# A change to a kernel

A Trainium2 kernel in raw Bass. Each change is traced through the code before it is run; then its result is given, and at the end why.

## The inputs

From the reference program:

~~~python
D_MODEL = 1024
BATCH = 1
SEQ = 512
DEPTH = 2
D_FF = 4 * D_MODEL
EPS = 1e-6
NEG_BIG = -1e30
M_HEADS = 4
M_DIM = D_MODEL // 16
M_WIDTH = M_HEADS * M_DIM
M_CONV = 4
M_CHUNK = 128
A_HEADS = 4
A_DIM = D_MODEL // 16
A_WIDTH = A_HEADS * 2 * A_DIM
ROT_DIM = A_DIM // 4
ROPE_THETA = 500000.0
Q_BLOCK = 128
H_HEADS = 4
H_DK = D_MODEL // 16
H_DV = D_MODEL // 16
H_WIDTH = H_HEADS * H_DV
H_CHUNK = 64
D_MIX = M_WIDTH + A_WIDTH + H_WIDTH
M_COLS = 4 * M_WIDTH + 2 * M_HEADS
A_COLS = 3 * A_WIDTH
H_COLS = 4 * H_WIDTH
D_IN = M_COLS + A_COLS + H_COLS
N_A_LAYERS = DEPTH // 2
N_B_LAYERS = DEPTH - N_A_LAYERS
D_FF_2 = ((8 * D_MODEL // 3 + 255) // 256) * 256
N_FFN_PER_LAYER = 2
POOL_WINDOWS = (2, 4, 8, 16)
POOL_GROUPS = len(POOL_WINDOWS)
POOL_GROUP_DIM = D_MODEL // POOL_GROUPS
ATTN_GROUPS = ((128, 1), (512, 4), (2048, 16))
N_ATTN_GROUPS = len(ATTN_GROUPS)
HEAD_DIM = 64
HEADS_PER_GROUP = D_MODEL // (2 * HEAD_DIM)
O_WIDTH = HEADS_PER_GROUP * HEAD_DIM
def setup_inputs(seed=0):
    out = dict(first_inputs(seed))
    for name, value in second_inputs(seed + 1).items():
        if name != "x":
            out[name + "_2"] = value
    return out
def setup_inputs(seed=0):
    import zlib
    import numpy as np
    out = dict(_drawn_inputs(seed))
    spreads = {}
    factors = {'mlstm_norm_g': 22.603,
     'diff_q_norm_g': 4.649,
     'diff_k_norm_g': 4.394,
     'diff_subln_g': 4.06,
     'hgrn_lb_param': 2.904,
     'hgrn_norm_g': 24.03,
     'kv_norm_gain_2': 61.357,
     'norm2_g': 2.84,
     'pool_scale_2': 23.56,
     'norm_gain_2': 4.376}
    for name, (base, spread) in spreads.items():
        noise = np.random.default_rng([zlib.crc32(name.encode()), seed]).standard_normal(out[name].shape)
        drawn = base * np.exp(spread * noise) if base else spread * noise
        out[name] = __import__('jax').numpy.asarray(drawn.astype(out[name].dtype))
    for name, factor in factors.items():
        out[name] = (out[name] * factor).astype(out[name].dtype)
    return out
~~~

## The kernel

This version passes the check below. Parts that the changes do not touch are left out, as marked.

~~~python
import math
from collections import namedtuple
import numpy as np
import concourse.bass as bass
from concourse import mybir
F32 = mybir.dt.float32
F32R = mybir.dt.float32r
BF16 = mybir.dt.bfloat16
U8 = mybir.dt.uint8
I32 = mybir.dt.int32
ALU = mybir.AluOpType
ACT = mybir.ActivationFunctionType
AX = mybir.AxisListType
P = 128
# ... lines 15 to 17 left out
KC = D // P
HD = 64
# ... lines 20 to 24 left out
OW = 8 * HD
# ... lines 26 to 29 left out
SLOT = 2048
# ... lines 31 to 41 left out
def constants():
# ... lines 43 to 45 left out
    c[:, C_BLOCK] = (k // HD) == (q // HD)
# ... lines 47 to 50 left out
    for m, half, width in ((C_ROT_A, 8, 16), (C_ROT_B, 32, 64)):
        for p in range(P):
            r = p % HD
# ... lines 54 to 57 left out
    for j in range(8):
        for p in range(P):
            c[p, C_IND, 16 * j + 2 * j + p // HD] = 1
    sel = np.zeros((16, 8, P), np.float32)
    for j in range(8):
        sel[2 * j, j, :HD] = 1
        sel[2 * j + 1, j, HD:] = 1
    half = 8
    inv_a = (np.float32(500000.0) ** (-np.arange(half, dtype=np.float32) / np.float32(half))).astype(np.float32)
    inv_b = (np.float32(10000.0) ** (-np.arange(0, HD, 2, dtype=np.float32) / np.float32(HD))).astype(np.float32)
# ... lines 68 to 71 left out
    turned = p % HD < 2 * half
# ... lines 73 to 81 left out
BASE = 16512
TILE = T * 4
RING_AT = BASE
X_AT = RING_AT + 6 * SLOT * 4
# ... lines 86 to 90 left out
Phase = namedtuple("Phase", "name first count nk tiles evac norm")
def phases():
    out, first = {}, 0
    def add(name, count, nk, tiles, evac, norm=False):
        nonlocal first
        out[name] = Phase(name, first, count, nk, tiles, evac, norm)
# ... lines 97 to 121 left out
PHASES = phases()
UNITS = [ph for ph in PHASES.values() for _ in range(ph.count)]
def words(ph):
    return ph.nk * (ph.tiles * P if ph.tiles else HD)
class Signal:
    def __init__(self, nc, name, values):
        self.handle, self.n, self.name, self.values = nc.alloc_semaphore(name), 0, name, values
    def tick(self, *event, by=1):
        self.n += by
        if event:
            self.values[(self.name, event)] = self.n
        return self.handle
# ... lines 134 to 143 left out
    def wait_ge(self, signal, value):
        if self.counting:
            return
        if self.through.get(signal.name, 0) < value:
            self.through[signal.name] = value
            self.e.wait_ge(signal.handle, value)
def weave(*streams):
    streams = list(streams)
    while streams:
        for s in list(streams):
            for _ in range(s[1]):
# ... lines 155 to 158 left out
def every(n, steps):
    for i, _ in enumerate(steps):
        if i % n == n - 1:
            yield
def run(steps):
    for _ in steps:
# ... lines 165 to 171 left out
SPLIT_GAIN = {"out0": R_NORM2, "out1": R_NORM2 + KC, "down01": R_NORM1 + KC, "down11": R_GAIN2}
ORDER = {"out0": (0, 1, 6, 7, 3, 2, 5, 4), "out1": (0, 1, 6, 7, 3, 2, 5, 4)}
POOL_SUMS = (0,)
class Kernel:
# ... lines 176 to 184 stand in the diff
        self.scr = at("scr", [P, 2 * KC, T], F32, offset=XH_AT)
        self.u = at("u", [P, U_TILES, T], F32, offset=BIG_AT)
        self.mh = at("mh", [P, KC, T], F32R, offset=BIG_AT + 28 * TILE)
        self.ml = at("ml", [P, KC, T], F32R, offset=BIG_AT + 36 * TILE)
        self.spare = at("spare", [P, 2 * KC, T], F32, offset=BIG_AT + 28 * TILE)
        self.ah = at("ah", [P, 16, T], F32R, offset=BIG_AT)
        self.al = at("al", [P, 16, T], F32R, offset=BIG_AT + 16 * TILE)
        self.al2 = at("al2", [P, 12, T], F32R, offset=BIG_AT + 12 * TILE)
        self.f_own = at("f", [P, KC, T], F32, offset=BIG_AT + 26 * TILE)
        self.qkv = at("qkv", [P, 36, T], F32, offset=BIG_AT)
        self.oh = at("oh", [P, 4, T], F32R, offset=BIG_AT + 36 * TILE)
        self.ol = at("ol", [P, 4, T], F32R, offset=BIG_AT + 40 * TILE)
# ... lines 197 to 207 left out
        self.freq = self.keep("freq", [P, 1], F32)
        self.gate_b = self.keep("gate_b", [4, 4], F32)
        self.lb = self.keep("lb", [P, 8], F32)
        self.tiny = self.keep("tiny", [P, 64], F32)
# ... lines 212 to 218 stand in the diff
        self.norm_pe, self.norm_v, self.norm_a = self.new_signal("norm_product"), self.new_signal("norm_vector"), self.new_signal("norm_root")
        self.start_pe, self.start_v = self.new_signal("start_turned"), self.new_signal("start_vector")
        self.counts, self.spilled = self.new_signal("counts_landed"), self.new_signal("spilled")
        self.reloaded = [self.new_signal(f"reloaded{j}") for j in range(6)]
        self.out_pe, self.out_a, self.stored = self.new_signal("out_turned"), self.new_signal("out_copied"), self.new_signal("stored")
        self.m_pe, self.m_v, self.m_a = self.new_signal("mlstm_product"), self.new_signal("mlstm_vector"), self.new_signal("mlstm_curve")
        self.h_pe, self.h_v, self.h_a = self.new_signal("hgrn_product"), self.new_signal("hgrn_vector"), self.new_signal("hgrn_curve")
        self.d_pe, self.d_v, self.d_a = self.new_signal("diff_product"), self.new_signal("diff_vector"), self.new_signal("diff_curve")
        self.d_landed = self.new_signal("diff_tables_landed")
        self.dh_pe, self.dh_v, self.dh_a = [[self.new_signal(f"heads{n}_{what}") for n in range(2)] for what in ("product", "vector", "curve")]
        self.b_pe, self.b_v, self.b_a = [[self.new_signal(f"dilated{n}_{what}") for n in range(2)] for what in ("product", "vector", "curve")]
        self.r_landed, self.r_v, self.r_a = self.new_signal("positions_landed"), self.new_signal("rotary_vector"), self.new_signal("rotary_curve")
        self.w_pe, self.w_v, self.w_a = self.new_signal("weight_product"), self.new_signal("weight_vector"), self.new_signal("weight_curve")
    def new_signal(self, name):
        self.signals.append(Signal(self.nc, name, self.values))
        return self.signals[-1]
    def keep(self, name, shape, dtype):
        size = math.prod(shape[1:]) * {U8: 1, BF16: 2}.get(dtype, 4)
        t = self.nc.alloc_sbuf_tensor_at(name, shape, dtype, offset=self.small)
# ... lines 238 to 271 left out
    def halves(self, weights, nk, w, row, col):
        h = nk // 2
# ... lines 274 to 278 left out
    def sources(self, ph, j):
# ... lines 280 to 288 left out
        if name.startswith("down"):
            return self.halves(d["w_down"][int(name[4])], ph.nk, P, int(name[5]) * F1_GROUPS[0] * P, j * P)
        if name.startswith("back"):
            l, i = divmod("abcd".index(name[4]), 2)
            return self.halves(d["ffn_w_down_2"][l, i], ph.nk, P, int(name[5]) * F2_GROUPS[0] * P, j * P)
        if name == "pool_group":
            return self.halves(d["pool_w_group_2"][0][j], 2, 2 * P, 0, 0)
        table = {"pool_in": d["pool_w_in_2"][0], "pool_out": d["pool_w_out_2"][0], "k": d["w_k_2"], "v": d["w_v_2"],
# ... lines 297 to 306 stand in the diff
                src = self.dram["w_in"][l][:, GATES + 4 * s:GATES + 4 * s + 4].rearrange("(k p) n -> p k n", p=P)
                dst = raw[:, 0:KC * HD].rearrange("p (k n) -> p k n", n=HD)[:, :, 32 * s:32 * s + 4]
                sp.e.dma_start(dst, src).then_inc(self.raw_landed[slot].tick(u, by=16), 16)
        elif ph.evac == "swiglu":
            l, i = divmod("abcd".index(ph.name[6]), 2)
            col = (int(ph.name[7]) * F2_GROUPS[0] + j) * P
            for s, w in enumerate(("ffn_w_gate_2", "ffn_w_up_2")):
                src = self.dram[w][l, i].rearrange("(k p) n -> p k n", p=P)[:, :, col:col + P]
                dst = raw[:].rearrange("p (k s n) -> p k s n", s=2, n=P)[:, :, s, :]
                sp.e.dma_start(dst, src).then_inc(self.raw_landed[slot].tick(u, by=16), 16)
        else:
            for at, h, w, src in self.sources(ph, j):
# ... lines 319 to 337 stand in the diff
        pe = self.pe
        if name.startswith("out"):
            l = int(name[3])
            if k < 2:
                pe.wait_ge(self.m_v, self.m_v["mixed", l, k])
            elif k < 6:
# ... lines 344 to 350 left out
            pe.wait_ge(self.w_v, self.w_v["o", k])
        elif self.part_v[name, k]:
            pe.wait_ge(self.part_v, self.part_v[name, k])
    def pe_dense(self, name):
# ... lines 355 to 361 stand in the diff
            if name.startswith("out") and j < 2:
                l = int(name[3])
                pe.wait_ge(self.h_v, self.h_v["mixed", l, 1])
                if j == 1:
                    pe.wait_ge(self.dh_v[0], self.dh_v[0]["mixed", l, 2])
            if name == "o" and j < 2:
# ... lines 368 to 374 stand in the diff
                    pe.e.matmul(bank[0:HD, :], hi[:, cut], self.xl[:, k, :], start=False, stop=False)
                    last = pe.e.matmul(bank[0:HD, :], lo[:, cut], self.xh[:, k, :], start=False, stop=k == KC - 1)
                last.then_inc(self.tile_done.tick(u), 1)
                yield
                self.unit = u + 1
                continue
            fresh = j == 0 or name == "pool_group"
            chunks = [(t, k) for k in ks for t in range(ph.tiles)] if fresh else [(t, k) for t in range(ph.tiles) for k in ks]
            w, count = ph.tiles * P, 0
            for t, k in chunks:
# ... lines 385 to 391 stand in the diff
                last = pe.e.matmul(bank, lo[:, at:at + P], xh, start=False, stop=k == ks[-1])
                if k == ks[-1]:
                    last.then_inc(self.tile_done.tick(u, t), 1)
                    if t == ph.tiles - 1:
                        self.tile_done.tick(u, by=0)
                count += 1
                if ph.norm and name != "q" and j == 1 and count == 4:
                    self.pe_spread()
                yield
            if j == 0 and ph.norm:
# ... lines 402 to 408 left out
    def pe_sum(self):
# ... lines 410 to 414 left out
        if n:
            pe.wait_ge(self.norm_v, self.norm_v["rs", n - 1])
# ... lines 417 to 419 left out
    def pe_spread(self):
        pe, n, spread = self.pe, self.norms, self.bank[7]
        pe.wait_ge(self.norm_v, self.norm_v["diagonal", n])
# ... lines 423 to 426 left out
    def dve_norm(self):
        v, n, t = self.v, self.norms, self.tiny
        v.wait_ge(self.norm_pe, self.norm_pe["sum", n])
        v.e.tensor_scalar(t[:, 0:4], self.bank[6][:, 0:4], 1.0 / D, EPS, ALU.mult, ALU.add).then_inc(self.norm_v.tick("mean", n), 1)
        v.wait_ge(self.norm_a, self.norm_a["root", n])
        v.e.reciprocal(t[:, 8:12], t[:, 4:8]).then_inc(self.norm_v.tick(), 1)
        v.wait_ge(self.norm_v, self.norm_v.n)
        for b in range(NB):
            last = v.e.tensor_scalar(self.ta[0][:, b * P:b * P + P], self.c(C_IDENT), t[:, 8 + b:9 + b], None, ALU.mult)
        last.then_inc(self.norm_v.tick("diagonal", n), 1)
        v.wait_ge(self.norm_pe, self.norm_pe["spread", n])
        v.e.tensor_copy(self.rs[:], self.bank[7][:]).then_inc(self.norm_v.tick("rs", n), 1)
        self.norms += 1
    def dve_rs(self):
        self.v.wait_ge(self.norm_v, self.norm_v["rs", self.norms - 1])
# ... lines 442 to 447 left out
    def dve_dense(self, name):
        ph = PHASES[name]
        tiles = max(1, ph.tiles)
        if ph.evac in ("residual_last", "f_last", "f_add_last"):
            self.dve_clear()
        for j in range(ph.count):
            u = ph.first + j
            for _ in range(ph.nk * ph.tiles if ph.tiles else 1):
# ... lines 456 to 461 stand in the diff
                self.dve_tile(ph, j, t, self.bank[2 * (u % 2) + t], read)
            self.tile_read.tick(u, by=0)
            self.unit = u + 1
    def dve_tile(self, ph, j, t, bank, read):
        v, name, evac, u = self.v, ph.name, ph.evac, ph.first + j
        jj, key = j * ph.tiles + t, (u, t)
# ... lines 468 to 478 left out
        elif evac in ("residual", "residual_last"):
            x = self.x[:, jj, :]
            v.e.tensor_tensor(x, bank[:], x, ALU.add).then_inc(read, 1)
            if evac == "residual_last":
                self.dve_square(key, jj)
                v.wait_ge(self.part_a, self.part_a["hi", u, t])
                v.e.scalar_tensor_tensor(self.xl[:, jj, :], x, self.gain(SPLIT_GAIN[name], jj), self.xh[:, jj, :].bitcast(F32),
                                         ALU.mult, ALU.subtract).then_inc(self.part_v.tick(CONSUMER[name], jj), 1)
        elif evac == "relu":
            self.dve_rs()
            v.e.scalar_tensor_tensor(self.ta[t][:], bank[:], 0.0, self.rs[:], ALU.max, ALU.mult).then_inc(read, 1)
            v.wait_ge(self.part_a, self.part_a["hi", u, t])
            v.e.tensor_tensor(self.al[:, jj, :], self.tb[t][:], self.ah[:, jj, :].bitcast(F32),
                              ALU.subtract).then_inc(self.part_v.tick(CONSUMER[name], jj), 1)
        elif evac == "swiglu":
# ... lines 494 to 498 left out
            if t == 1:
# ... lines 500 to 503 left out
                v.wait_ge(self.part_a, self.part_a["hi", u])
                v.e.tensor_tensor(self.al2[:, j, :], r[:], self.ah[:, j, :].bitcast(F32),
                                  ALU.subtract).then_inc(self.part_v.tick(CONSUMER[name], j), 1)
        elif evac == "grouped":
            if j:
                v.wait_ge(self.part_a, self.part_a["hi", u - 1, t])
                v.wait_ge(self.part_v, self.part_v[CONSUMER[name], jj - 2])
            v.e.tensor_scalar(self.ta[t][:], bank[:], self.gain(R_POOL, jj), None, ALU.mult).then_inc(read, 1)
            v.wait_ge(self.part_a, self.part_a["hi", u, t])
            v.wait_ge(self.tile_read, self.tile_read[u, t])
            v.e.tensor_tensor(self.xl[:, jj, :], self.ta[t][:], self.xh[:, jj, :].bitcast(F32),
                              ALU.subtract).then_inc(self.part_v.tick(CONSUMER[name], jj), 1)
# ... lines 516 to 523 left out
    def dve_square(self, key, jj):
# ... lines 525 to 529 left out
        if jj == KC - 1:
            self.part_v.tick("sum", self.norms, by=0)
    def dve_pooled(self, ph, j, t):
# ... lines 533 to 536 left out
        if j:
            v.wait_ge(self.part_a, self.part_a["hi", u - 1, t])
# ... lines 539 to 552 left out
        v.e.tensor_tensor(dst, dst, own, ALU.subtract).then_inc(self.part_v.tick("window", u, t), 1)
        v.wait_ge(self.part_v, self.part_v.n)
        v.wait_ge(self.part_a, self.part_a["hi", u, t])
        v.e.tensor_tensor(self.ml[:, 2 * j + t, :], dst, self.mh[:, 2 * j + t, :].bitcast(F32),
                          ALU.subtract).then_inc(self.part_v.tick("pool_group", 2 * j + t), 1)
    def act_norm(self):
        a, n = self.a, self.norms
        a.wait_ge(self.norm_v, self.norm_v["mean", n])
        a.e.activation(self.tiny[:, 4:8], self.tiny[:, 0:4], ACT.Sqrt).then_inc(self.norm_a.tick("root", n), 1)
        self.norms += 1
    def act_dense(self, name):
# ... lines 564 to 575 stand in the diff
    def act_tile(self, ph, j, t):
        a, name, evac, u = self.a, ph.name, ph.evac, ph.first + j
        jj = j * ph.tiles + t
        if evac == "residual_last":
# ... lines 580 to 582 left out
            a.e.activation(self.xh[:, jj, :], x, ACT.Copy, scale=self.gain(SPLIT_GAIN[name], jj)).then_inc(self.part_a.tick("hi", u, t), 1)
# ... lines 584 to 586 left out
        elif evac == "relu":
# ... lines 588 to 592 left out
            a.e.activation(self.ah[:, jj, :], self.tb[t][:], ACT.Copy).then_inc(self.part_a.tick("hi", u, t), 1)
        elif evac == "swiglu":
# ... lines 595 to 599 left out
            else:
                a.wait_ge(self.part_v, self.part_v["gated", u])
                a.e.activation(self.ah[:, j, :], self.ta[1][:], ACT.Copy).then_inc(self.part_a.tick("hi", u), 1)
        elif evac == "pooled":
            n = len(bin(POOL_WINDOWS[j])) - 3
            a.wait_ge(self.part_v, self.part_v["window", u, t])
            a.e.activation(self.mh[:, 2 * j + t, :], self.u[:, 8 + 2 * t + n % 2, :], ACT.Copy).then_inc(self.part_a.tick("hi", u, t), 1)
        elif evac == "grouped":
            a.wait_ge(self.tile_read, self.tile_read[u, t])
            a.e.activation(self.xh[:, jj, :], self.ta[t][:], ACT.Copy).then_inc(self.part_a.tick("hi", u, t), 1)
        elif evac in ("keys", "values") and t == 0 and u > PHASES["k"].first:
            self.act_spill(2 * (u - 1 - PHASES["k"].first))
        elif evac == "queries" and t == 0:
            for tile in (2 * j, 12 + 2 * j):
                a.e.dma_start(self.qkv[:, 12 + tile:14 + tile, :],
                              self.dram["kv"][tile:tile + 2].rearrange("j p t -> p j t")).then_inc(self.reloaded[j].tick("all", by=16), 16)
        elif evac == "queries" and (j, t) == (0, 1):
            self.act_rotary()
    def act_square(self, src, u, t, jj):
        a = self.a
        if jj:
            a.wait_ge(self.part_v, self.part_v[("added", u, t - 1) if t else ("added", u - 1, UNITS[u - 1].tiles - 1)])
        a.e.activation(self.tb[1][:], src, ACT.Square).then_inc(self.part_a.tick("square", u, t), 1)
    def act_spill(self, tile):
        a = self.a
        a.wait_ge(self.tile_read, self.tile_read[PHASES["k"].first + tile // 2])
        a.e.dma_start(self.dram["kv"][tile:tile + 2].rearrange("j p t -> p j t"),
                      self.qkv[:, tile:tile + 2, :]).then_inc(self.spilled.tick("all", by=16), 16)
    def dve_post_norm(self, gain, next_gain, consumer):
# ... lines 629 to 640 left out
        if next_gain is not None:
            self.dve_low(n, KC - 1, next_gain, consumer)
            self.dve_add_square(n, KC - 1)
            self.part_v.tick("sum", n + 1, by=0)
# ... lines 645 to 652 left out
    def dve_low(self, n, j, gain, consumer):
        v = self.v
        v.wait_ge(self.part_v, self.part_v["x", n, j])
        v.wait_ge(self.part_a, self.part_a["x hi", n, j])
        v.e.scalar_tensor_tensor(self.xl[:, j, :], self.x[:, j, :], self.gain(gain, j), self.xh[:, j, :].bitcast(F32),
                                 ALU.mult, ALU.subtract).then_inc(self.part_v.tick(consumer, j), 1)
    def act_post_norm(self, gain, next_gain):
        a, n = self.a, self.norms
        self.act_norm()
        for j in range(KC):
# ... lines 663 to 666 left out
            a.e.activation(self.xh[:, j, :], x, ACT.Copy, scale=self.gain(next_gain, j)).then_inc(self.part_a.tick("x hi", n, j), 1)
# ... lines 668 to 673 left out
    def sp_start(self):
        sp, d = self.sp, self.dram
        rows = self.u[:, 26, 0:2 * P].rearrange("p (a n) -> p a n", a=2)
        def load(dst, src):
            sp.e.dma_start(dst, src).then_inc(self.parameters.tick("all", by=16), 16)
# ... lines 679 to 684 left out
        for at, src in ((R_NORM1, long(d["norm1_g"])), (R_NORM2, long(d["norm2_g"])),
                        (R_GAIN2, d["norm_gain_2"].rearrange("l g (c p) -> (l g c) p", p=P))):
            load(rows[at:at + src.shape[0], 0, :], src)
        for at, src in ((R_KV, d["kv_norm_gain_2"].rearrange("(c p) -> c p", p=P)), (R_POOL, long(d["pool_scale_2"])),
                        (R_CONV, d["mlstm_conv_w"].rearrange("l k (c p) -> (l k c) p", p=P)),
                        (R_LB, long(d["hgrn_lb_param"])), (R_SUB, d["diff_subln_g"])):
            load(rows[at - P:at - P + src.shape[0], 1, :], src)
        for at, name in ((R_MN, "mlstm_norm_g"), (R_QN, "diff_q_norm_g"), (R_KN, "diff_k_norm_g"), (R_HN, "hgrn_norm_g")):
            for h in range(2):
                load(rows[at - P:at - P + 2, 1, h * HD:h * HD + HD], d[name])
# ... lines 695 to 699 left out
        pe, bank = self.pe, self.bank[5]
# ... lines 701 to 714 left out
    def dve_start(self):
# ... lines 716 to 729 left out
        v.e.tensor_scalar(self.cols[:, R_QN:R_QN + 2], self.cols[:, R_QN:R_QN + 2], HD ** -0.5, None,
# ... lines 731 to 738 left out
    def dve_start_low(self, j):
        v = self.v
        v.wait_ge(self.part_a, self.part_a["start hi", j])
        v.wait_ge(self.start_v, self.start_v["x", j])
        v.e.scalar_tensor_tensor(self.xl[:, j, :], self.x[:, j, :], self.gain(R_NORM1, j), self.xh[:, j, :].bitcast(F32),
                                 ALU.mult, ALU.subtract).then_inc(self.part_v.tick("in_m0", j), 1)
    def act_start(self):
# ... lines 746 to 751 stand in the diff
            a.e.activation(self.xh[:, j, :], x, ACT.Copy, scale=self.gain(R_NORM1, j)).then_inc(self.part_a.tick("start hi", j), 1)
            if j >= 2:
                a.wait_ge(self.part_g, self.part_g["start", j - 2])
            a.e.activation(self.tb[j % 2][:], x, ACT.Square).then_inc(self.part_a.tick("start square", j), 1)
    def pool_start(self):
# ... lines 757 to 763 left out
        self.part_g.tick("sum", 0, by=0)
# ... lines 765 to 774 left out
    def act_store(self):
        a = self.a
        for j in range(KC):
            a.wait_ge(self.out_pe, self.out_pe[j])
            a.e.activation(self.xt()[:, :, j * P:j * P + P], self.bank[4 + j % 2][:].rearrange("p (b t) -> p b t", b=NB),
                           ACT.Copy).then_inc(self.out_a.tick(j), 1)
    def sp_store(self):
        sp = self.sp
        for j in range(KC):
            sp.wait_ge(self.out_a, self.out_a[j])
            sp.e.dma_start(self.dram["out"][0].rearrange("(b p) d -> p b d", p=P)[:, :, j * P:j * P + P],
                           self.xt()[:, :, j * P:j * P + P]).then_inc(self.stored.tick("all", by=16), 16)
        sp.wait_ge(self.stored, self.stored.n)
    def act_rstd(self, s, tag, tiles, squares):
        a, n = self.a, len(squares)
        v_sig, pe_sig, a_sig = s
        for first in range(0, len(tiles), n):
            if first:
                a.wait_ge(pe_sig, pe_sig[(*tag, "sums", first - n)])
            for j in range(first, min(first + n, len(tiles))):
                last = a.e.activation(squares[j % n], tiles[j], ACT.Square)
# ... lines 796 to 802 left out
        cols = squares[0][:, 0:NB * 2 * len(tiles)]
# ... lines 804 to 807 left out
    def pe_rstd(self, s, tag, tiles, squares, rows, bank):
        pe, n, w = self.pe, len(squares), 2 * len(tiles)
        v_sig, pe_sig, a_sig = s
        ps, cols = self.bank[bank], squares[0][:, 0:NB * 2 * len(tiles)]
        for first in range(0, len(tiles), n):
            yield
            pe.wait_ge(a_sig, a_sig[(*tag, "squares", first)])
            for j in range(first, min(first + n, len(tiles))):
                last = self.mm(ps[0:w, :], self.const[:, C_IND, 16 * j:16 * j + w], squares[j % n], j == 0, j == len(tiles) - 1)
# ... lines 817 to 832 left out
    def dve_rstd(self, s, tag, tiles, squares, rows, bank):
        v, n, w = self.v, len(squares), 2 * len(tiles)
        v_sig, pe_sig, a_sig = s
        ps, cols = self.bank[bank], squares[0][:, 0:NB * 2 * len(tiles)]
        for first in range(0, len(tiles), n):
# ... lines 838 to 844 left out
        v.e.tensor_scalar(cols, ps[:, 0:NB * w], 1.0 / HD, EPS, ALU.mult, ALU.add).then_inc(v_sig.tick(*tag, "means"), 1)
# ... lines 846 to 853 left out
    def mlstm_parts(self):
        sp = lambda k: self.spare[:, k, :]
        weights = [self.spare[:, 4 * b:4 * b + 4, :] for b in range(2)]
        return sp, weights, sp(10), sp(11), sp(12)
    def by_block(self, t):
        return t.rearrange("p (b d) -> p b d", b=NB)
    def pe_mlstm(self, l):
        pe, done, v, a = self.pe, self.m_pe, self.m_v, self.m_a
        s_bank, row_bank, *sum_banks = [self.bank[b] for b in (4, 5, 6, 7)]
        sp, weights, enb, den, rows = self.mlstm_parts()
        r0, r1, r2 = [self.spare[0:4, k, :] for k in (13, 14, 15)]
        hot = self.tb[1][0:4, :].rearrange("p (h n) -> p h n", h=4)
        for _ in range(4):
# ... lines 867 to 872 left out
        for _ in range(4):
# ... lines 874 to 885 left out
        def scores(h, b):
            i, part = h // 2, slice(h % 2 * HD, h % 2 * HD + HD)
# ... lines 888 to 896 left out
        for i in range(2):
            vt = sp(8), sp(9)
# ... lines 899 to 934 left out
        yield from self.pe_rstd((v, done, a), ("norm", l), [self.u[:, MV + i, :] for i in range(2)],
                                [self.ta[0][:], self.ta[1][:]], rows, 5)
        for i in range(2):
            pe.wait_ge(v, v["norm", l, "rstd"])
            self.mm(self.bank[4 + i][:], self.sel[0:4, i, :], rows[0:4, :]).then_inc(done.tick("rstd", l, i), 1)
            yield
    def dve_mlstm(self, l):
        v, done, pe, a = self.v, self.m_v, self.m_pe, self.m_a
        s_bank, row_bank, *sum_banks = [self.bank[b] for b in (4, 5, 6, 7)]
        sp, weights, enb, den, rows = self.mlstm_parts()
        md = sp(12)
# ... lines 946 to 949 left out
        v.e.memset(self.by_block(sp(8))[:, :, HD:P], 1.0)
        v.e.memset(self.by_block(sp(9))[:, :, 0:HD], 1.0).then_inc(done.tick("ones", l), 1)
# ... lines 952 to 963 left out
        v.e.scalar_tensor_tensor(r1, r1, 0.0, r2, ALU.min, ALU.subtract).then_inc(done.tick(), 1)
# ... lines 965 to 967 left out
        v.e.tensor_tensor(r0, r0, r2, ALU.subtract).then_inc(done.tick("source", l), 1)
# ... lines 969 to 996 left out
        for i in range(2):
            yield
            for e in range(2):
# ... lines 1000 to 1003 left out
                for b in range(NB):
                    view = wt[:, 0:b + 1, b * P:b * P + P]
                    v.wait_ge(pe, pe["scores", l, h, b])
                    v.e.scalar_tensor_tensor(view, s_bank[:, 0:(b + 1) * P].rearrange("p (j t) -> p j t", t=P), HD ** -0.5, view,
# ... lines 1008 to 1019 left out
            for e in range(2):
                part = slice(e * HD, e * HD + HD)
# ... lines 1022 to 1024 left out
        yield from self.dve_rstd((done, pe, a), ("norm", l), [self.u[:, MV + i, :] for i in range(2)],
# ... lines 1026 to 1030 left out
    def act_mlstm(self, l):
        a, done, pe, v = self.a, self.m_a, self.m_pe, self.m_v
        s_bank, row_bank, *sum_banks = [self.bank[b] for b in (4, 5, 6, 7)]
        sp, weights, enb, den, rows = self.mlstm_parts()
# ... lines 1035 to 1099 left out
    def dve_into_mix(self, done, a, j, t, gain, bank, factor, event):
# ... lines 1101 to 1107 left out
        v.e.tensor_tensor(self.ml[:, j, :], t, self.mh[:, j, :].bitcast(F32), ALU.subtract).then_inc(done.tick(*event), 1)
    def act_into_mix(self, done, v, j, t, event):
        a = self.a
        a.wait_ge(v, v[("gated", *event[1:])])
        a.e.activation(self.mh[:, j, :], t, ACT.Copy).then_inc(done.tick(*event), 1)
# ... lines 1113 to 1115 left out
    def act_diff(self, l):
# ... lines 1117 to 1119 left out
        a.e.dma_start(self.u[:, 2:4, :].rearrange("p a t -> p (a t)"), self.dram["rot"]).then_inc(self.d_landed.tick("rot", l, by=16), 16)
        a.e.dma_start(bufs[4][:, 0:4 * HD], self.dram["diff_lambda"][l:l + 1].rearrange("l a n -> l (a n)").to_broadcast([P, 4 * HD])
                      ).then_inc(self.d_landed.tick("all", l, by=16), 16)
# ... lines 1123 to 1137 left out
    def dve_diff(self, l):
# ... lines 1139 to 1150 left out
        v.e.tensor_tensor(t[:, 36:37], t[:, 35:36], t[:, 34:35], ALU.subtract).then_inc(done.tick(), 1)
# ... lines 1152 to 1156 left out
    def pe_heads(self, l, n, banks):
        pe, done, v, a = self.pe, self.dh_pe[n], self.dh_v[n], self.dh_a[n]
        bufs, cos, sin, rows = self.diff_parts()
        at, p0, p1 = bufs[3 * n:3 * n + 3]
# ... lines 1161 to 1163 left out
        for h in (n, n + 2):
# ... lines 1165 to 1216 left out
            pe.wait_ge(v, v["diagonal", l, h])
# ... lines 1218 to 1220 left out
    def dve_heads(self, l, n, banks):
        v, done, pe, a = self.v, self.dh_v[n], self.dh_pe[n], self.dh_a[n]
        bufs, cos, sin, rows = self.diff_parts()
        at, p0, p1 = bufs[3 * n:3 * n + 3]
        s_banks, o_bank = [self.bank[b] for b in banks[0:2]], self.bank[banks[2]]
        st = self.tiny[:, 40 + 8 * n:48 + 8 * n]
        for h in (n, n + 2):
# ... lines 1228 to 1273 left out
            v.e.tensor_scalar(col, s_banks[1][:, 0:NB], 1.0 / (2 * HD), EPS, ALU.mult, ALU.add).then_inc(done.tick("mean", l, h), 1)
# ... lines 1275 to 1281 left out
            last.then_inc(done.tick("diagonal", l, h), 1)
# ... lines 1283 to 1289 left out
            v.e.tensor_tensor(self.ml[:, 2 + h, :], p0, self.mh[:, 2 + h, :].bitcast(F32), ALU.subtract).then_inc(done.tick("mixed", l, h), 1)
            yield
    def act_heads(self, l, n, banks):
        a, done, pe, v = self.a, self.dh_a[n], self.dh_pe[n], self.dh_v[n]
        bufs, cos, sin, rows = self.diff_parts()
        at, p0, p1 = bufs[3 * n:3 * n + 3]
        s_banks, o_bank = [self.bank[b] for b in banks[0:2]], self.bank[banks[2]]
        st = self.tiny[:, 40 + 8 * n:48 + 8 * n]
        for h in (n, n + 2):
# ... lines 1299 to 1303 left out
            a.e.activation(vt, o_bank[:], ACT.Copy).then_inc(done.tick("tokens", l, h), 1)
            yield
            for qb in range(NB):
# ... lines 1307 to 1321 left out
                a.e.activation(at[:, 0:w], s_banks[0][:, 0:w], ACT.Copy).then_inc(done.tick("turned", l, h, qb), 1)
# ... lines 1323 to 1326 left out
            a.e.activation(p0, o_bank[:], ACT.Copy).then_inc(done.tick("out", l, h), 1)
# ... lines 1328 to 1336 left out
            a.e.activation(self.mh[:, 2 + h, :], p0, ACT.Copy).then_inc(done.tick("mixed", l, h), 1)
            yield
    def dve_lower_bounds(self):
# ... lines 1340 to 1345 left out
        for l in range(DEPTH):
            v.e.tensor_tensor(t[:, 2 + 2 * l:4 + 2 * l], p[l], t[:, 0:2], ALU.subtract).then_inc(done.tick("bounds"), 1)
# ... lines 1348 to 1362 left out
    def pe_hgrn(self, l, banks):
        pe, done, v, a = self.pe, self.h_pe, self.h_v, self.h_a
        b, dd, z, at, kt, qs, ks, st, keep, rows, out = self.hgrn_parts()
# ... lines 1366 to 1431 left out
        for i in range(2):
            pe.wait_ge(v, v["norm", l, "rstd"])
            self.mm(both[i][:], self.sel[0:4, i, :], rows[0:4, :]).then_inc(done.tick("rstd", l, i), 1)
            yield
    def dve_hgrn(self, l, banks):
        v, done, pe, a = self.v, self.h_v, self.h_pe, self.h_a
        b, dd, z, at, kt, qs, ks, st, keep, rows, out = self.hgrn_parts()
        x_bank, y_bank = both = [self.bank[k] for k in banks]
        blocks = lambda t: t.rearrange("p (b t) -> p b t", b=NB)
        v.wait_ge(self.tile_done, self.tile_done[PHASES[f"in_ah{l}"].first + 9])
# ... lines 1442 to 1444 left out
        for i in range(2):
# ... lines 1446 to 1465 left out
            def decayed(n):
# ... lines 1467 to 1471 left out
                v.e.tensor_tensor(cut(dd)[:, :, 0, :], r, cut(b)[:, :, 0, :], ALU.subtract).then_inc(done.tick("gap", l, i, n), 1)
# ... lines 1473 to 1498 left out
            v.e.tensor_tensor(blocks(ks), last.to_broadcast([P, NB, P]), blocks(b), ALU.subtract).then_inc(done.tick("gap to end", l, i), 1)
# ... lines 1500 to 1529 left out
    def act_hgrn(self, l, banks):
        a, done, pe, v = self.a, self.h_a, self.h_pe, self.h_v
        b, dd, z, at, kt, qs, ks, st, keep, rows, out = self.hgrn_parts()
# ... lines 1533 to 1535 left out
        for i in range(2):
# ... lines 1537 to 1548 left out
            a.e.activation(vt, x_bank[:], ACT.Copy).then_inc(done.tick("tokens", l, i), 1)
# ... lines 1550 to 1576 left out
            a.e.activation(kt, x_bank[:], ACT.Copy).then_inc(done.tick("keys", l, i), 1)
# ... lines 1578 to 1593 left out
    def act_rotary(self):
        a = self.a
        cos, sin, t, ang, pos = self.rotary_parts()
        a.wait_ge(self.tile_done, self.tile_done[PHASES["q"].first])
        a.e.dma_start(pos, self.dram["positions_2"].to_broadcast([P, T])).then_inc(self.r_landed.tick("positions", by=16), 16)
# ... lines 1599 to 1636 left out
    def pe_dilated(self, n):
        pe, done, v, a = self.pe, self.b_pe[n], self.b_v[n], self.b_a[n]
        t1, t2, vt, p_bufs, banks, stats = self.dilated_parts(n)
        s_banks, turn_bank, o_bank = [self.bank[b] for b in banks[0:2]], self.bank[banks[2]], self.bank[banks[3]]
        first = PHASES["q"].first
# ... lines 1642 to 1702 left out
    def dve_dilated(self, n):
        v, done, pe, a = self.v, self.b_v[n], self.b_pe[n], self.b_a[n]
        t1, t2, vt, p_bufs, banks, stats = self.dilated_parts(n)
        s_banks, o_bank = [self.bank[b] for b in banks[0:2]], self.bank[banks[3]]
        first = PHASES["q"].first
# ... lines 1708 to 1742 left out
    def act_dilated(self, n):
        a, done, pe, v = self.a, self.b_a[n], self.b_pe[n], self.b_v[n]
        t1, t2, vt, p_bufs, banks, stats = self.dilated_parts(n)
        s_banks, turn_bank = [self.bank[b] for b in banks[0:2]], self.bank[banks[2]]
        first = PHASES["q"].first
        if n:
            a.wait_ge(self.tile_done, self.tile_done[first + 5])
        old = None
        while self.items:
# ... lines 1752 to 1758 left out
            a.e.activation(vt, turn_bank[:], ACT.Copy).then_inc(done.tick("tokens", *it), 1)
            yield
            for r, (pairs, spans) in enumerate(self.rounds(g)):
# ... lines 1762 to 1772 left out
                for e, bank in enumerate((turn_bank, s_banks[1])):
                    w = len(pairs) * P
                    a.wait_ge(pe, pe["turned", *it, r, e])
                    a.e.activation(p_bufs[e][:, 4 * r * P:4 * r * P + w], bank[:, 0:w], ACT.Copy).then_inc(done.tick("turned", *it, r, e), 1)
# ... lines 1777 to 1780 left out
        first = PHASES["q"].first
# ... lines 1782 to 1815 left out
    def dve_weights(self):
# ... lines 1817 to 1832 left out
        for g in range(3):
            v.e.tensor_tensor(rows[0][g], top, rows[0][g], ALU.subtract).then_inc(done.tick("below", g), 1)
# ... lines 1835 to 1848 left out
        for i in range(4):
# ... lines 1850 to 1864 left out
            v.e.tensor_tensor(self.ol[:, i, :], acc[:], self.oh[:, i, :].bitcast(F32), ALU.subtract).then_inc(done.tick("o", i), 1)
    def act_weights(self):
# ... lines 1867 to 1871 left out
        for i in range(4):
            a.wait_ge(v, v["sum", i])
            a.e.activation(self.oh[:, i, :], self.tb[i % 2][:], ACT.Copy).then_inc(done.tick("o", i), 1)
    def dve_operand_c(self):
        v = self.v
        for j in range(KC):
            v.wait_ge(self.part_a, self.part_a["c hi", j])
            v.e.scalar_tensor_tensor(self.ml[:, j, :], self.x[:, j, :], self.gain(R_GAIN2 + 6 * KC, j), self.mh[:, j, :].bitcast(F32),
                                     ALU.mult, ALU.subtract).then_inc(self.part_v.tick("gateupc0", j), 1)
    def act_operand_c(self):
        a = self.a
        a.wait_ge(self.part_v, self.part_v["x", self.norms - 2, KC - 1])
        for j in range(KC):
            a.e.activation(self.mh[:, j, :], self.x[:, j, :], ACT.Copy,
                           scale=self.gain(R_GAIN2 + 6 * KC, j)).then_inc(self.part_a.tick("c hi", j), 1)
    def mixers(self, l, rest, mlstm, diff, heads, hgrn, out):
        first = PHASES[f"in_ah{l}"].first
# ... lines 1889 to 1909 left out
    def tensor(self):
        self.pe_start()
        for l in range(DEPTH):
            run(self.pe_dense(f"in_m{l}"))
            run(self.pe_dense(f"gates{l}"))
            self.mixers(l, self.pe_dense(f"in_ah{l}"), self.pe_mlstm(l), self.pe_diff(l), lambda n, banks: self.pe_heads(l, n, banks),
                        lambda banks: self.pe_hgrn(l, banks), self.pe_dense(f"out{l}"))
# ... lines 1917 to 1939 left out
    def vector(self):
        gain = lambda l, g: R_GAIN2 + (l * 6 + g) * KC
        self.dve_start()
        for l in range(DEPTH):
# ... lines 1944 to 1947 left out
            self.mixers(l, self.dve_dense(f"in_ah{l}"), self.dve_mlstm(l), self.dve_diff(l), lambda n, banks: self.dve_heads(l, n, banks),
                        lambda banks: self.dve_hgrn(l, banks), self.dve_dense(f"out{l}"))
# ... lines 1950 to 1969 left out
        for n in range(2):
            self.b_v[n].tick("all out", by=0)
# ... lines 1972 to 1977 left out
    def scalar(self):
# ... lines 1979 to 1981 left out
        for l in range(DEPTH):
# ... lines 1983 to 1986 left out
            self.mixers(l, self.act_dense(f"in_ah{l}"), self.act_mlstm(l), self.act_diff(l), lambda n, banks: self.act_heads(l, n, banks),
                        lambda banks: self.act_hgrn(l, banks), self.act_dense(f"out{l}"))
# ... lines 1989 to 1995 left out
        for g in range(4):
            a.e.dma_start(self.u[:, 14 + g, :], self.dram["inv_count"][g:g + 1, :].to_broadcast([P, T])).then_inc(self.counts.tick("all", by=16), 16)
# ... lines 1998 to 2015 left out
        self.act_post_norm(gain(1, 3), gain(1, 4))
        for name in ("gateupd0", "backd0", "gateupd1", "backd1"):
            run(self.act_dense(name))
        self.act_post_norm(gain(1, 5), None)
# ... lines 2020 to 2029 stand in the diff
        for u in range(1, len(UNITS)):
            self.sp_load(u)
        self.sp_store()
    def build(self):
        nc = self.nc
        for counting in (True, False):
            for s in self.signals:
                s.n = 0
            engines = [Blank()] * 5 if counting else [nc.tensor, nc.vector, nc.scalar, nc.gpsimd, nc.sync]
# ... lines 2039 to 2045 stand in the diff
_INS = ["x", "norm1_g", "w_in", "mlstm_conv_w", "mlstm_gate_b", "mlstm_norm_g", "diff_q_norm_g", "diff_k_norm_g",
        "diff_lambda", "diff_subln_g", "hgrn_lb_param", "hgrn_norm_g", "w_out", "norm2_g", "w_up", "w_down",
        "positions_2", "norm_gain_2", "ffn_w_gate_2", "ffn_w_up_2", "ffn_w_down_2", "pool_w_in_2", "pool_w_group_2",
        "pool_scale_2", "pool_w_out_2", "kv_norm_gain_2", "w_k_2", "w_v_2", "attn_w_q_2", "attn_w_o_2"]
def kernel(**inputs):
# ... lines 2051 to 2055 left out
    dram = {name: nc.dram_tensor(f"in_{name}", a.shape, mybir.dt.from_np(a.dtype), kind="ExternalInput").ap()
            for name, a in arrays.items()}
    dram["kv"] = nc.dram_tensor("kv", (24, P, T), F32).ap()
    dram["out"] = nc.dram_tensor("out", (1, T, D), F32, kind="ExternalOutput").ap()
# ... lines 2060 to 2062 left out
~~~

## The check

Each version is built for the chip and then run in the instruction-level simulator with its race detector on. The run must end, and the outputs must be finite and agree with the reference within bounds. A version can fail by a data race, a semaphore race, a deadlock, NaN or inf, wrong values, a read of memory that it has not written, or a refusal by the build. The simulator fills memory that was never written with NaN and refuses most reads of bytes that still belong to an earlier tile.

## Change 1, to the kernel above

~~~diff
--- before.py
+++ after.py
@@ -176,9 +176,9 @@
     def __init__(self, nc, dram):
         self.nc, self.dram, self.values, self.signals = nc, dram, {}, []
         at = nc.alloc_sbuf_tensor_at
-        self.raw = [at(f"raw{s}", [P, SLOT], F32, offset=RING_AT + s * SLOT * 4) for s in range(2)]
-        self.whi = [at(f"whi{s}", [P, SLOT], F32R, offset=RING_AT + (2 + s) * SLOT * 4) for s in range(2)]
-        self.wlo = [at(f"wlo{s}", [P, SLOT], F32R, offset=RING_AT + (4 + s) * SLOT * 4) for s in range(2)]
+        self.raw = [at(f"raw{s}", [P, SLOT], F32, offset=RING_AT + s * SLOT * 4) for s in range(3)]
+        self.wlo = [at(f"wlo{s}", [P, SLOT], F32R, offset=RING_AT + s * SLOT * 4) for s in range(3)]
+        self.whi = [at(f"whi{s}", [P, SLOT], F32R, offset=RING_AT + (3 + s) * SLOT * 4) for s in range(3)]
         self.x = at("x", [P, KC, T], F32, offset=X_AT)
         self.xh = at("xh", [P, KC, T], F32R, offset=XH_AT)
         self.xl = at("xl", [P, KC, T], F32R, offset=XL_AT)
@@ -212,7 +212,7 @@
         assert self.small <= END, self.small - END
         self.bank = [nc.alloc_psum_tensor(f"bank{i}", [P, T], F32) for i in range(8)]
         self.x_landed, self.parameters = self.new_signal("x_landed"), self.new_signal("parameters_landed")
-        self.raw_landed = [self.new_signal("raw_landed0"), self.new_signal("raw_landed1")]
+        self.raw_landed = [self.new_signal(f"raw_landed{s}") for s in range(3)]
         self.hi_made, self.lo_made = self.new_signal("hi_made"), self.new_signal("lo_made")
         self.tile_done, self.tile_read = self.new_signal("tile_done"), self.new_signal("tile_read")
         self.part_v, self.part_a, self.part_g = self.new_signal("operand_made"), self.new_signal("curve_made"), self.new_signal("squares_summed")
@@ -297,10 +297,10 @@
                  "q": d["attn_w_q_2"][0], "o": d["attn_w_o_2"][0]}
         return self.halves(table[name], ph.nk, 2 * P, 0, j * 2 * P)
     def sp_load(self, u):
-        sp, ph, slot = self.sp, UNITS[u], u % 2
-        j, raw = u - ph.first, self.raw[u % 2]
-        if u >= 2:
-            sp.wait_ge(self.lo_made, self.lo_made[u - 2])
+        sp, ph, slot = self.sp, UNITS[u], u % 3
+        j, raw = u - ph.first, self.raw[slot]
+        if u >= 3:
+            sp.wait_ge(self.tile_done, self.tile_done[u - 3])
         if ph.tiles == 0:
             l = int(ph.name[5])
             for s in range(2):
@@ -319,19 +319,20 @@
                 dst = raw[:, at:at + h * w].rearrange("p (k n) -> p k n", n=w)
                 sp.e.dma_start(dst, src).then_inc(self.raw_landed[slot].tick(u, by=16), 16)
     def act_hi(self, u):
-        if u >= len(UNITS) or u <= self.rounded:
+        if u >= len(UNITS):
             return
-        self.rounded = u
-        a, slot, n = self.a, u % 2, words(UNITS[u])
+        a, slot, n = self.a, u % 3, words(UNITS[u])
+        if u >= 3:
+            a.wait_ge(self.tile_done, self.tile_done[u - 3])
         a.wait_ge(self.raw_landed[slot], self.raw_landed[slot][u])
-        if u >= 2:
-            a.wait_ge(self.tile_done, self.tile_done[u - 2])
         a.e.activation(self.whi[slot][:, 0:n], self.raw[slot][:, 0:n], ACT.Copy).then_inc(self.hi_made.tick(u), 1)
     def pool_lo(self, u):
         if u >= len(UNITS):
             return
-        g, slot, n = self.g, u % 2, words(UNITS[u])
+        g, slot, n, ph = self.g, u % 3, words(UNITS[u]), UNITS[u]
         g.wait_ge(self.hi_made, self.hi_made[u])
+        if ph.norm and u == ph.first + 2:
+            g.wait_ge(self.norm_v, self.norm_v["diagonal of", ph.name])
         g.e.tensor_tensor(self.wlo[slot][:, 0:n], self.raw[slot][:, 0:n], self.whi[slot][:, 0:n].bitcast(F32),
                           ALU.subtract).then_inc(self.lo_made.tick(u), 1)
     def pe_operand(self, name, j, k):
@@ -355,7 +356,7 @@
         ph, pe = PHASES[name], self.pe
         ks = ORDER.get(name, tuple(range(ph.nk)))
         for j in range(ph.count):
-            u, slot = ph.first + j, (ph.first + j) % 2
+            u, slot, banks = ph.first + j, (ph.first + j) % 3, 2 * ((ph.first + j) % 2)
             pe.wait_ge(self.lo_made, self.lo_made[u])
             if u >= 2:
                 pe.wait_ge(self.tile_read, self.tile_read[u - 2])
@@ -368,7 +369,7 @@
                 pe.wait_ge(self.w_v, self.w_v["o", 3])
             hi, lo = self.whi[slot], self.wlo[slot]
             if ph.tiles == 0:
-                bank = self.bank[2 * slot]
+                bank = self.bank[banks]
                 for k in range(KC):
                     cut = slice(k * HD, k * HD + HD)
                     pe.e.matmul(bank[0:HD, :], hi[:, cut], self.xh[:, k, :], start=k == 0, stop=False)
@@ -385,7 +386,7 @@
                 if fresh and t == 0:
                     self.pe_operand(name, j, k)
                 at = k * w + t * P
-                bank = self.bank[2 * slot + t][:]
+                bank = self.bank[banks + t][:]
                 xh, xl = self.operand(name, j, k)
                 pe.e.matmul(bank, hi[:, at:at + P], xh, start=k == ks[0], stop=False)
                 pe.e.matmul(bank, hi[:, at:at + P], xl, start=False, stop=False)
@@ -456,6 +457,7 @@
                 yield
             if j == 0 and ph.norm:
                 self.dve_norm()
+                self.norm_v.tick("diagonal of", name, by=0)
             for t in range(tiles):
                 self.v.wait_ge(self.tile_done, self.tile_done[(u, t) if ph.tiles else u])
                 read = self.tile_read.tick(u, t)
@@ -564,12 +566,13 @@
         ph = PHASES[name]
         for j in range(ph.count):
             u = ph.first + j
-            self.act_hi(u + 1)
-            for _ in range(ph.nk * ph.tiles if ph.tiles else 1):
+            steps = ph.nk * ph.tiles if ph.tiles else 1
+            for n in range(steps):
+                if n == steps // 2:
+                    self.act_hi(u + 2)
                 yield
             if j == 0 and ph.norm:
                 self.act_norm()
-                self.act_hi(u + 2)
             for t in range(ph.tiles):
                 self.act_tile(ph, j, t)
             self.unit = u + 1
@@ -746,6 +749,7 @@
         a = self.a
         a.e.dma_start(self.xt(), self.dram["x"][0].rearrange("(b p) d -> p b d", p=P)).then_inc(self.x_landed.tick("x", by=16), 16)
         self.act_hi(0)
+        self.act_hi(1)
         for j in range(KC):
             a.wait_ge(self.start_v, self.start_v["x", j])
             x = self.x[:, j, :]
@@ -2020,10 +2024,11 @@
         self.act_store()
     def gpsimd(self):
         self.pool_lo(0)
+        self.pool_lo(1)
         self.pool_start()
         for ph in PHASES.values():
             for j in range(ph.count):
-                self.pool_lo(ph.first + j + 1)
+                self.pool_lo(ph.first + j + 2)
     def sync(self):
         self.sp_load(0)
         self.sp_start()
@@ -2039,7 +2044,6 @@
             self.pe, self.v, self.a, self.g, self.sp = [Queue(e, counting) for e in engines]
             for program in (self.tensor, self.vector, self.scalar, self.gpsimd, self.sync):
                 self.unit = self.norms = self.cleared = 0
-                self.rounded = -1
                 program()
 def build(nc, dram):
     Kernel(nc, dram).build()
~~~

### Trace

1. The diff, hunk by hunk.
- `__init__`: `raw`, `wlo` and `whi` become three slots each. `raw[s]` and `wlo[s]` share offset `RING_AT + s * SLOT * 4`; `whi[s]` takes ring places 3 to 5.
- `raw_landed`: three semaphores instead of two.
- `sp_load`: slot `u % 3`; the wait on `lo_made[u - 2]` becomes one on `tile_done[u - 3]`.
- `act_hi`: slot `u % 3`, wait on `tile_done[u - 3]`, `rounded` guard gone.
- `pool_lo`: slot `u % 3`, a wait on `norm_v["diagonal of", ph.name]` at `u == ph.first + 2`, and a subtraction that is now in place.
- `pe_dense`: slot for weights, `banks = 2 * (u % 2)` for PSUM, in three places.
- `dve_dense`: a zero tick names "diagonal of" after `dve_norm`.
- `act_dense`: `act_hi(u + 2)` at mid unit replaces `act_hi(u + 1)` at the start and the extra call after `act_norm`.
- `act_start`, `gpsimd`: unit 1 primed early; Pool's loop runs two units ahead.
- `build`: `rounded` removed.

2. Space. The ring held 2+2+2 slots; now places 0-2 serve raw and wlo, and 3-5 serve whi. The highest end is `RING_AT + 6 * SLOT * 4`, which is exactly `X_AT`. No growth. One more semaphore joins some fifty, against the 256 on the core, of which some are reserved.

3. Does the subtraction destroy an input still needed? `wlo[slot][:, 0:n]` is written from `raw[slot][:, 0:n]`, same address, same 4-byte element, unit step. Each element is read before its own result exists, and each Pool core keeps its own partitions, so one-for-one in-place is sound. The other reader of raw is `act_hi(u)`, and `g.wait_ge(self.hi_made, self.hi_made[u])` stands before the write. `hi_made` is attached to the activation itself, so it marks completion. Pool touches SBUF only. PE reads wlo as F32R, and Pool's output is typed F32R.

4. Can a load overwrite wlo under the PE? Take u = 3, slot 0. The load waits `tile_done[0]`, recorded after the last tile's final matmul. The Trainium skill's TensorE page says MATMULs start and complete in program order, so every read of `wlo[0]` is over. That chain also includes Pool's write (PE waited `lo_made[0]`) and the Activation read (Pool waited `hi_made[0]`). Middle trip u = 10: slot 1, waits unit 7, the previous holder of slot 1. Last trip: the same formula. Units 0, 1, 2 meet untouched slots. The lost `lo_made` wait is covered by the stronger one.

5. Can whi be overwritten early? `act_hi(u)` waits `tile_done[u - 3]`; PE's reads of that slot are done, and Pool's read of it preceded `lo_made[u - 3]`, which PE waited on. Closed.

6. Landing semaphores. Several DMAs of a unit add 16 each to `raw_landed[slot]`, and Activation waits for the unit's full count. The skill's DMA page warns of two transfers in flight filling one count. The next user of the semaphore is u + 3, issued only after `tile_done[u]`, hence after every transfer of u landed. Within a unit the total is awaited, so partial fills cannot satisfy it.

7. Gates loads are partial: `[:, :, 32 * s:32 * s + 4]` of each 64, while `act_hi` reads all `8 * HD = 512` words. Is the remainder ever unwritten? in_m has 4 * 256 columns in 256-wide units, so four units are expected (the phase table is left out), making gates0 unit 4, slot 1. Unit 1 filled that slot with 2048 words, then Pool left its residuals there. Those are finite and ordered through `tile_done[1]`. The unused columns feed other output rows only; stale contents there were weights before and are residuals now.

8. PSUM. `banks` is 0 or 2 by unit parity, matching `self.bank[2 * (u % 2) + t]` in `dve_dense` and the kept `tile_read[u - 2]` wait. Had `2 * slot` remained, slot 2 would have reached bank 4; both printed uses were changed. Lines 392-408 are partly left out, and nothing printed there uses slot.

9. Coverage of hi. Start makes 0 and 1; unit u makes u + 2. Each unit therefore appears once and in order, which is what dropping `rounded` needs. The gates case has steps = 1, `1 // 2 = 0`, so the call occurs at n = 0. At the tail `u >= len(UNITS)` returns. Pool makes 0, 1, then u + 2: the same sequence.

10. Start-up as a possible cycle. Activation now needs `raw_landed` of unit 1 before its x loop. SP issues `sp_load(0)`, `sp_start`, `sp_load(1)`; printed lines of `sp_start` show loads without waits (a few are left out). Pool runs `pool_lo(1)` before `pool_start`, needing only `hi_made[1]`, which Activation issues before it waits `part_g`. No ring of waits.

11. Steady state. At mid u Activation waits `raw_landed` of u + 2, whose load waits `tile_done[u - 1]`. The former code already waited `tile_done[u - 1]` at the start of u, so the wait moved later in Activation's stream. Unit u + 1's hi, formerly made at the start of u, is now made at mid u - 1. PE's unit u - 1 needs hi from mid u - 3. Woven mixer steps gain no earlier block.

12. The new Pool wait. "diagonal of" is ticked after `dve_norm`, so its value is that of "rs", later than the name suggests. Is that a deadlock? "rs" needs the spread, issued in unit first + 1 at count 4 (for q, elsewhere in left-out lines). Unit first + 1 needs `lo_made[first + 1]`, which Pool issues before the waiting instruction. PE's unit first + 2, the consumer, already waits `tile_read[first]`, whose Vector instruction comes after `dve_norm` in program order. So no dependency direction is new. For in_m0: Pool stops at unit 2, PE runs units 0 and 1, the spread goes out, "rs" arrives. The key is set in the counting pass under the same name, and `UNITS[u]` ties it to phases that really have a third unit.

13. Weighing. No fault found. The riskiest access is SP's DMA into `raw[slot]` over the live `wlo[slot]`; `sp.wait_ge(self.tile_done, self.tile_done[u - 3])` closes it. Residual doubt lies in left-out lines, such as where `xt()` lives or another use of the ring. The arithmetic is unchanged, so values should agree. The forecast is a pass.

Verdict before the run: it passes the check (chance of passing: 86 in 100).

### Result

The version read memory that it had not written, or went out of bounds.

~~~text
RuntimeError: Attempt to read data for sbuf tensor raw1_50 (id: 7) accessed memory that's potentially conflicting with
  - wlo1_53 (line 180, 
~~~

## Trying a fix

The message, cut after "line 180", says that a read of `raw1` met bytes owned by `wlo1`, the tensor now allocated at the same offset. With four `in_m0` units, as is likely, `gates0` is unit 4 in slot 1. Pool wrote all 2048 words of `wlo1` for unit 1. The gates load then writes only four words in every 32 of the first 512, yet `act_hi` reads all 512 through `raw1`. Step 7 saw these leftovers and accepted them as finite; they belong to another tensor. The shared offset in `__init__` set this off. The repair must read only loaded words. `pool_lo` has the same wide read. Narrowing both views keeps the shared ring; clearing the slot would need another ordered write.

~~~diff
--- before.py
+++ after.py
@@ -326,5 +326,8 @@
             a.wait_ge(self.tile_done, self.tile_done[u - 3])
         a.wait_ge(self.raw_landed[slot], self.raw_landed[slot][u])
-        a.e.activation(self.whi[slot][:, 0:n], self.raw[slot][:, 0:n], ACT.Copy).then_inc(self.hi_made.tick(u), 1)
+        hi, raw = self.whi[slot][:, 0:n], self.raw[slot][:, 0:n]
+        if UNITS[u].tiles == 0:
+            hi, raw = [t.rearrange("p (k n) -> p k n", n=32)[:, :, 0:4] for t in (hi, raw)]
+        a.e.activation(hi, raw, ACT.Copy).then_inc(self.hi_made.tick(u), 1)
     def pool_lo(self, u):
         if u >= len(UNITS):
@@ -334,6 +337,8 @@
         if ph.norm and u == ph.first + 2:
             g.wait_ge(self.norm_v, self.norm_v["diagonal of", ph.name])
-        g.e.tensor_tensor(self.wlo[slot][:, 0:n], self.raw[slot][:, 0:n], self.whi[slot][:, 0:n].bitcast(F32),
-                          ALU.subtract).then_inc(self.lo_made.tick(u), 1)
+        lo, raw, hi = self.wlo[slot][:, 0:n], self.raw[slot][:, 0:n], self.whi[slot][:, 0:n].bitcast(F32)
+        if ph.tiles == 0:
+            lo, raw, hi = [t.rearrange("p (k n) -> p k n", n=32)[:, :, 0:4] for t in (lo, raw, hi)]
+        g.e.tensor_tensor(lo, raw, hi, ALU.subtract).then_inc(self.lo_made.tick(u), 1)
     def pe_operand(self, name, j, k):
         pe = self.pe
~~~

The two gates loads fill 16 blocks of four words, and both views now name exactly those. PE still reads every column, but the others hold finite `whi` and `wlo` values from the slot's previous unit, under their own tensors, and feed only unused output rows. No space or semaphore count changes. The remaining risks are stale columns at `gates1`, whose predecessor rests on the phase table, and a fault later in the run that the early stop hid; both look modest. Chance of passing: 84 in 100.

The patched version passed the check.

The run confirms that narrowing both views removes the refused read; neither hunk was tested alone, and the patched version was not run on a chip. The patch removes the reads through `raw` of words last written as `wlo`, and gives up no wait or slot; PE still reads the stale columns, under their own tensors. "The repair must read only loaded words" is too strong: the same cause allows clearing the slot by an ordered write. The four `in_m0` units and the predecessor of `gates1` rest on the left-out phase table.

## Why change 1 failed

The deciding rule is the check's own: the simulator "refuses most reads of bytes that still belong to an earlier tile". A write under one name takes over only the bytes that it covers. In the version before the change the same partial load met a separate `raw`, so the leftovers were `raw`'s own older weights.

The rule is the check's, as stated and as the message shows it. On a chip the leftovers are finite and ordered by `tile_done[1]`, and they reach only other output rows, so only the checker objects. Not run on a chip.

The trace in hindsight. Step 7 went wrong. It found the partial gates load, the 512-word read and slot 1 with unit 1's residuals in it, then closed on "Those are finite and ordered through `tile_done[1]`". That answers a race or a NaN. It does not answer the check's sentence on bytes of an earlier tile.

The missing question was under which name the 448 unloaded words were last written. The equal offsets in `self.raw = [at(f"raw{s}"...` and `self.wlo = [at(f"wlo{s}"...`, together with the `32 * s:32 * s + 4` load, showed it before the run.

Step 3 has the same gap: it held the in-place subtraction sound because the addresses match, without asking whether every word that Pool reads as `raw` had been loaded as `raw` in the gates unit. The ordering and PSUM steps (4, 5, 6, 8) hold on recount. Step 13's "No fault found" rests on step 7's closing; it named SP's load as the riskiest access and put the residual doubt in left-out lines, while the aliasing, the partial load and the full-width read were all printed. The patched version passed with those two reads narrowed, so no second fault showed.

To carry over. When a change lays two named buffers on the same bytes, find every load that fills only part of the buffer and check that each full-width read under that name touches only words last written under it; finite and ordered leftovers do not satisfy this check.
